# A change to a kernel

A Trainium2 kernel in Tile. Each change is traced through the code before it is run; then its result is given, and at the end why.

## The inputs

From the reference program:

~~~python
D_MODEL = 1024
BATCH = 1
SEQ = 256
DEPTH = 2
GRID_W = 64
EPS = 1e-6
NA_HEADS = 8
NA_HEAD_DIM = 64
NA_WIN_R = 8
NA_WIN_C = 16
NA_QCOLS = 16
NA_KCOLS = 2 * NA_WIN_C
GLA_HEADS = 4
GLA_DK = 64
GLA_DV = 128
GLA_GATE_RANK = 16
GLA_GATE_TAU = 16.0
GLA_CHUNK = 64
MLA_HEADS = 4
MLA_Q_RANK = 256
MLA_KV_RANK = 256
MLA_NOPE = 128
MLA_ROPE = 64
MLA_V = 128
MLA_QBLOCK = 128
ROPE_THETA = 10000.0
D_FF = 2816
N_BRANCH = 3
NA_W = NA_HEADS * NA_HEAD_DIM
GLA_QK_W = GLA_HEADS * GLA_DK
GLA_V_W = GLA_HEADS * GLA_DV
MLA_QK_HEAD = MLA_NOPE + MLA_ROPE
MLA_V_W = MLA_HEADS * MLA_V
IN_SPLITS = (NA_W, NA_W, NA_W,
             GLA_QK_W, GLA_QK_W, GLA_V_W, GLA_V_W, GLA_GATE_RANK, GLA_GATE_RANK,
             MLA_Q_RANK, MLA_KV_RANK, MLA_ROPE,
             N_BRANCH * D_MODEL)
D_IN = 6752
kernel_name = "hybrid_na_gla_mla_macaron_encoder"
~~~

The reference program's inputs, by name, type and shape:

~~~text
x: float32 [1, 256, 1024]
ffn1_norm: float32 [2, 1024]
ffn1_w1: float32 [2, 1024, 2816]
ffn1_w3: float32 [2, 1024, 2816]
ffn1_w2: float32 [2, 2816, 1024]
mix_norm: float32 [2, 1024]
w_in: float32 [2, 1024, 6752]
na_q_norm: float32 [2, 64]
na_k_norm: float32 [2, 64]
na_rpb: float32 [2, 8, 15, 31]
gla_gf_up: float32 [2, 16, 256]
gla_gf_bias: float32 [2, 256]
gla_gb_up: float32 [2, 16, 256]
gla_gb_bias: float32 [2, 256]
gla_out_norm: float32 [2, 128]
mla_cq_norm: float32 [2, 256]
mla_ckv_norm: float32 [2, 256]
mla_w_uq: float32 [2, 256, 768]
mla_w_ukv: float32 [2, 256, 1024]
mla_q_norm: float32 [2, 192]
mla_k_norm: float32 [2, 192]
w_br_na: float32 [2, 512, 1024]
w_br_gla: float32 [2, 512, 1024]
w_br_mla: float32 [2, 512, 1024]
w_out: float32 [2, 1024, 1024]
ffn2_norm: float32 [2, 1024]
ffn2_w1: float32 [2, 1024, 2816]
ffn2_w3: float32 [2, 1024, 2816]
ffn2_w2: float32 [2, 2816, 1024]
~~~

## The kernel

This version passes the check below. Parts that the changes do not touch are left out, as marked.

~~~python
import numpy as np
import concourse.bass as bass
import concourse.tile as tile
from concourse import mybir
F32 = mybir.dt.float32
F32R = mybir.dt.float32r
BF = mybir.dt.bfloat16
I32 = mybir.dt.int32
AF = mybir.ActivationFunctionType
ALU = mybir.AluOpType
AX = mybir.AxisListType
DEPTH = 2
D = 1024
SEQ = 256
DFF = 2816
NCH = DFF // 256
NB = DFF // 128
EPS = 1e-6
GATE0 = 416
GATEN = 408
SPLIT_AHEAD = 2
RAW_BUFS = 3
HL_BUFS = 4
S2_BUFS = 31
FIRST_R = 2
ROW = {}
_o = 0
for _n, _w in (("gn", 128), ("qn", 192), ("kn", 192), ("cq", 256), ("ckv", 256)):
    ROW[_n] = (_o, _o + _w)
    _o += _w
ROWN = _o
COL = {"naq": 0, "nak": 1, "gf": 2, "gb": 4}
COLN = 6
class Task:
    def __init__(self, gen, wait):
        self.gen, self.wait, self.done = gen, wait, False
def body(tc, T):
    nc = tc.nc
    from contextlib import ExitStack
    ctx = ExitStack()
    with ctx:
        ctx.enter_context(tc.manual_schedule())
        cst = ctx.enter_context(tc.tile_pool(name="cst", bufs=1))
        wp = ctx.enter_context(tc.tile_pool(name="wp", bufs=1))
        sp = ctx.enter_context(tc.tile_pool(name="sp", bufs=1))
        sm = ctx.enter_context(tc.tile_pool(name="sm", bufs=1))
        pp = ctx.enter_context(tc.tile_pool(name="pp", bufs=1, space=bass.MemoryType.PSUM))
        PE, ACT, DVE, POOL = nc.tensor, nc.scalar, nc.vector, nc.gpsimd
        def s2(shape=(128, 512), dt=F32):
            return sp.tile(list(shape), dt, name="s2", tag="s2", bufs=S2_BUFS)
        def small(n, dt=F32, tag="sm", bufs=24):
            return sm.tile([128, n], dt, name=tag, tag=tag, bufs=bufs)
        def bank(tag, bufs):
            return pp.tile([128, 512], F32, name=tag, tag=tag, bufs=bufs)
        acc_t = lambda: bank("acc", 4)
        tr_t = lambda: bank("ta", 4)
        at_t = lambda: bank("ta", 4)
        units = []
        for l in range(DEPTH):
            W = T["layers"][l]
            for c in range(NB):
                units.append((W["f1_w13"][c], 2048))
            for u in range(NCH):
                units.append((W["f1_w2"][u], 2048))
            def add(nm):
                for kh in range(2):
                    units.append((W["in_" + nm][kh], 2048))
            add("m")
            add("gr")
            add("r")
            units.append((W["uq"], 1536))
            add("nv")
            add("nq")
            units.append((W["ukv"], 2048))
            add("gv")
            add("nk")
            for j in range(2):
                units.append((W["in_qk"][j], 2048))
            for g in range(4):
                for kh in range(2):
                    units.append((W["in_g"][g, kh], 4 * GATEN))
            for h in range(2):
                for kh in range(2):
                    units.append((W["in_late"][h, kh], 2048))
            for b in ("na", "mla", "gla"):
                for h in range(2):
                    units.append((W["br_" + b][h], 2048))
            for u in range(4):
                units.append((W["out"][u], 2048))
            for c in range(NB):
                units.append((W["f2_w13"][c], 2048))
            for u in range(NCH):
                units.append((W["f2_w2"][u], 2048))
        NU = len(units)
        raws, hls = {}, {}
        st = {"dma": 0, "hi": 0, "lo": 0, "next": 0}
        def dma_to(i):
            while st["dma"] <= min(i, NU - 1):
                j = st["dma"]
                ap, F = units[j]
                r = wp.tile([128, 2048], F32, name="raw", tag="raw", bufs=RAW_BUFS)
                if j == 0:
                    for q in range(4):
                        nc.sync.dma_start(out=r[:, q * 512:q * 512 + 512], in_=ap[:, q * 512:q * 512 + 512])
                else:
                    nc.sync.dma_start(out=r[:, :F], in_=ap)
                raws[j] = r
                st["dma"] += 1
        def half(p):
            j, h = divmod(p, 2)
            F = units[j][1]
            return j, h, slice(h * F // 2, (h + 1) * F // 2)
        def emit_hi():
            j, h, sl = half(st["hi"])
            dma_to(j)
            if h == 0:
                hls[j] = wp.tile([128, 2, 2048], F32R, name="hl", tag="hl", bufs=HL_BUFS)
            ACT.activation(out=hls[j][:, 0, sl], in_=raws[j][:, sl], func=AF.Copy)
            st["hi"] += 1
        def emit_lo():
            j, h, sl = half(st["lo"])
            hl, r = hls[j], raws[j]
            DVE.tensor_tensor(out=hl[:, 1, sl], in0=r[:, sl], in1=hl[:, 0, sl].bitcast(F32), op=ALU.subtract)
            st["lo"] += 1
            if h == 1:
                del raws[j]
                dma_to(j + RAW_BUFS)
        def split_to(n):
            n = min(n, 2 * NU)
            while st["lo"] < n:
                if st["hi"] == st["lo"]:
                    emit_hi()
                emit_lo()
        def unit():
            i = st["next"]
            st["next"] += 1
            split_to(2 * i + 3)
            return hls[i]
        def fill():
            lim = 2 * min(st["next"] + SPLIT_AHEAD, NU)
            while st["lo"] < st["hi"]:
                emit_lo()
            for _ in range(2 if st["hi"] < lim - 1 else 1):
                if st["hi"] < lim:
                    emit_hi()
        tasks = []
        def step(tk):
            try:
                tk.wait = next(tk.gen) or 1
            except StopIteration:
                tk.done = True
                tasks.remove(tk)
        def tick(fill_last=False):
            if not fill_last:
                fill()
            for tk in list(tasks):
                if tk.done:
                    continue
                tk.wait -= 1
                if tk.wait <= 0:
                    step(tk)
            if fill_last:
                fill()
        def spawn(gen, wait=1):
            tk = Task(gen, wait)
            tasks.append(tk)
            return tk
        def finish(tk):
            while not tk.done:
                step(tk)
        x = cst.tile([128, 2, D], F32, name="x")
        idt = cst.tile([128, 128], F32, name="idt")
        xT = cst.tile([128, 2, 2, 8, 128], F32R, name="xT")
        gates = cst.tile([128, 2, 2048], F32, name="gates")
        rope = cst.tile([128, 2, 2, 64], F32, name="rope")
        am = cst.tile([128, 64], I32, name="am")
        aT = [cst.tile([128, 2, 2, 128], F32, name=f"aT{t}") for t in range(2)]
        gcol = cst.tile([128, 8], F32, name="gcol")
        mhalf = cst.tile([128, 16], F32, name="mhalf")
        ones = cst.tile([128, 1], F32, name="ones")
        zT = cst.tile([32, 2, 256], F32R, name="zT")
        def load_consts():
            nc.sync.dma_start(out=rope, in_=T["rope"])
            nc.sync.dma_start(out=am, in_=T["am"])
            for t in range(2):
                POOL.memset(aT[t], 0.0)
        def load_gain(ap):
            g = small(8, tag="gain", bufs=2)
            nc.sync.dma_start(out=g, in_=ap)
            return g
        params = {}
        def load_params(l):
            W = T["layers"][l]
            row = sp.tile([128, ROWN], F32, name="row", tag="row", bufs=1)
            nc.sync.dma_start(out=row, in_=W["row"].partition_broadcast(128))
            col = sp.tile([128, COLN], F32, name="col", tag="col", bufs=2)
            nc.sync.dma_start(out=col, in_=W["col"])
            gup = sp.tile([32, 512], F32, name="gup", tag="gup", bufs=1)
            nc.sync.dma_start(out=gup, in_=W["gup"])
            params[l] = (row, col, gup)
        def junk(n):
            return sp.tile([128, 512], BF, name="junk", tag="junk", bufs=1)[:, :n]
        def split_bank(ps, hi, lo, n=512):
            ACT.activation(out=hi, in_=ps, func=AF.Copy)
            DVE.tensor_tensor(out=lo, in0=ps, in1=hi.bitcast(F32), op=ALU.subtract)
        rs_x = {}
        rs_sq, rs_b, ss_x = {}, {}, {}
        def xdst(t, h):
            return [xT[:, t, w, 4 * h:4 * h + 4, :].rearrange("p k n -> p (k n)") for w in range(2)]
        def norm_task(t, h, G):
            sl = slice(h * 512, h * 512 + 512)
            if h == 0:
                ss_x[t] = small(2)
            yield 1
            ps = tr_t()
            for k in range(4):
                PE.transpose(ps[:, k * 128:(k + 1) * 128], x[:, t, h * 512 + k * 128:h * 512 + k * 128 + 128], idt)
            for k in range(4):
                kk = 4 * h + k
                ACT.activation(out=xT[:, t, 0, kk, :], in_=ps[:, k * 128:(k + 1) * 128], func=AF.Copy,
                               scale=G[:, kk:kk + 1])
            for k in range(4):
                kk = 4 * h + k
                DVE.scalar_tensor_tensor(out=xT[:, t, 1, kk, :], in0=ps[:, k * 128:(k + 1) * 128],
                                         scalar=G[:, kk:kk + 1], in1=xT[:, t, 0, kk, :].bitcast(F32),
                                         op0=ALU.mult, op1=ALU.subtract)
            ACT.activation(out=junk(512), in_=x[:, t, sl], func=AF.Square, accum_out=ss_x[t][:, h:h + 1])
            if h == 1:
                rs_tk[t] = spawn(rs_task(t))
        rs_tk = {}
        def rs_task(t):
            ss = ss_x[t]
            DVE.tensor_tensor(out=ss[:, 0:1], in0=ss[:, 0:1], in1=ss[:, 1:2], op=ALU.add)
            r = rs_x[t] = small(1)
            DVE.tensor_scalar(ss[:, 1:2], ss[:, 0:1], 1.0 / D, EPS, op0=ALU.mult, op1=ALU.add)
            POOL.tensor_tensor(out=r, in0=ss[:, 1:2], in1=mhalf[:, 0:1], op=ALU.pow)
            yield 1
            for count in (64, 256):
                q = rs_sq[t, count] = small(1)
                DVE.tensor_scalar(q, r, r, 1.0 / count, op0=ALU.mult, op1=ALU.mult)
        def rs_ready():
            for t in range(2):
                finish(rs_tk[t])
        def rs_bcast():
            rs_ready()
            ps = tr_t()
            for t in range(2):
                PE.transpose(ps[:, t * 128:t * 128 + 128], rs_x[t].to_broadcast([128, 128]), idt)
            o = rs_b["x"] = sp.tile([128, 256], F32, name="rsb", tag="rsb", bufs=1)
            ACT.activation(out=o, in_=ps[:, :256], func=AF.Copy)
        def start_first():
            POOL.memset(mhalf, -0.5)
            POOL.memset(ones, 1.0)
            ACT.activation(out=junk(1), in_=ones, func=AF.Copy)
            nc.scalar.dma_start(out=gcol, in_=T["gcol"])
            nc.gpsimd.dma_start(out=idt, in_=T["ident"])
            xr = [s2((128, 2, 256)) for _ in range(4)]
            for j in range(2):
                raws[j] = wp.tile([128, 2048], F32, name="raw", tag="raw", bufs=RAW_BUFS)
            for q in range(4):
                sl = slice(q * 512, q * 512 + 512)
                nc.sync.dma_start(out=xr[q], in_=T["xT"][:, 2 * q:2 * q + 2, :])
                nc.sync.dma_start(out=raws[0][:, sl], in_=units[0][0][:, sl])
            for p in range(2):
                sl = slice(p * 1024, p * 1024 + 1024)
                nc.sync.dma_start(out=raws[1][:, sl], in_=units[1][0][:, sl])
            st["dma"] = 2
            hl = hls[0] = wp.tile([128, 2, 2048], F32R, name="hl", tag="hl", bufs=HL_BUFS)
# ... lines 269 to 272 left out
            def part(acc, hl, ks, b):
                o = acc[b][:, :256].rearrange("p (t n) -> p t n", t=2)
                for k in ks:
                    a = k * 256 + b * 128
                    mm(o, hl[:, 0, a:a + 128], xT[:, :, 0, k, :], k == 0, False)
                    mm(o, hl[:, 0, a:a + 128], xT[:, :, 1, k, :], False, False)
                    mm(o, hl[:, 1, a:a + 128], xT[:, :, 0, k, :], False, k == 7)
            accs = [[at_t(), at_t()], [acc_t(), acc_t()]]
            raw0 = raws[0]
            for q in range(4):
                sl = slice(q * 512, q * 512 + 512)
                ks = (2 * q, 2 * q + 1)
                for k in ks:
                    ACT.activation(out=xT[:, :, 0, k, :], in_=xr[q][:, k % 2, :].rearrange("p (t n) -> p t n", t=2),
                                   func=AF.Copy, scale=gcol[:, k:k + 1])
                ACT.activation(out=hl[:, 0, sl], in_=raw0[:, sl], func=AF.Copy)
                for k in ks:
                    DVE.scalar_tensor_tensor(out=xT[:, :, 1, k, :],
                                             in0=xr[q][:, k % 2, :].rearrange("p (t n) -> p t n", t=2),
                                             scalar=gcol[:, k:k + 1], in1=xT[:, :, 0, k, :].bitcast(F32),
                                             op0=ALU.mult, op1=ALU.subtract)
                DVE.tensor_tensor(out=hl[:, 1, sl], in0=raw0[:, sl], in1=hl[:, 0, sl].bitcast(F32), op=ALU.subtract)
                for b in range(2):
                    part(accs[0], hl, ks, b)
            st["next"] = 2
            for p in range(2):
                split_to(3 + p)
                for b in range(2):
                    part(accs[1], hls[1], range(4 * p, 4 * p + 4), b)
                if p == 0:
                    split_to(4)
            split_to(6)
            for t in range(2):
                ss_x[t] = small(2)
                for h in range(2):
                    ACT.activation(out=junk(512), in_=x[:, t, h * 512:h * 512 + 512], func=AF.Square,
                                   accum_out=ss_x[t][:, h:h + 1])
            for t in range(2):
                rs_tk[t] = run(rs_task(t))
                step(rs_tk[t])
            return accs
        def X(hl, k, t):
            return xT[:, t, hl, k, :]
        def mm(out, lhsT, rhs, start, stop):
            PE.matmul(out=out, lhsT=lhsT, rhs=rhs, start=start, stop=stop, skip_group_check=True)
        def burst(acc, lh, hl, ks, t, N, start, stop, k0=0):
            n = len(ks)
            for i, k in enumerate(ks):
                a, b = (i + k0) * N, (i + k0 + 1) * N
                mm(acc, lh(0, k, t), hl[:, 0, a:b], start and i == 0, False)
                mm(acc, lh(0, k, t), hl[:, 1, a:b], False, False)
                mm(acc, lh(1, k, t), hl[:, 0, a:b], False, stop and i == n - 1)
        def run(g):
            return spawn(g)
        def drain(f, t, acc):
            g = f(t, acc)
            if g is None:
                return None
            return run(g)
        def dense8(N, evac, pre=None, between=None):
            tks = []
            if pre is not None:
                ua, ub = unit(), unit()
                for t in range(2):
                    for h in range(2):
                        finish(pre[t, h])
                    acc = acc_t()
                    burst(acc[:, :N], X, ua, range(4), t, N, True, False)
                    tick(t == 0)
                    burst(acc[:, :N], X, ub, range(4, 8), t, N, False, True)
                    tks.append(drain(evac, t, acc))
                    tick()
                return tks
            accs = [acc_t(), acc_t()]
            for kh in range(2):
                u = unit()
                for t in range(2):
                    if kh == 0 and between:
                        between(t)
                    burst(accs[t][:, :N], X, u, range(4 * kh, 4 * kh + 4), t, N, kh == 0, kh == 1)
                    if kh:
                        tks.append(drain(evac, t, accs[t]))
                    tick()
            return tks
        def wide_out(first, lhs, nu, done):
            accs = {}
            hold = []
            for u in range(nu):
                hl = unit()
                if u >= nu - 2:
                    hold.append((u, hl))
                    continue
                for t in range(2):
                    if u == 0:
                        accs[t] = (acc_t(), acc_t())
                    wide_burst(accs[t], lhs, u, hl, t, u == 0, False)
                    tick()
            for t in range(2):
                for h in range(2):
                    for u, hl in hold:
                        for kk in range(2):
                            a = kk * 1024 + h * 512
                            mm(accs[t][h], lhs(0, u, kk, t), hl[:, 0, a:a + 512], False, False)
                            mm(accs[t][h], lhs(0, u, kk, t), hl[:, 1, a:a + 512], False, False)
                            mm(accs[t][h], lhs(1, u, kk, t), hl[:, 0, a:a + 512], False, u == nu - 1 and kk == 1)
                    done(t, h, accs[t][h])
                    tick(True)
        def wide_burst(acc, lhs, u, hl, t, start, stop):
            for kk in range(2):
                s, e = start and kk == 0, stop and kk == 1
                for w in range(2):
                    for h in range(2):
                        mm(acc[h], lhs(0, u, kk, t), hl[:, w, kk * 1024 + h * 512:kk * 1024 + h * 512 + 512],
                           s and w == 0, False)
                for h in range(2):
                    mm(acc[h], lhs(1, u, kk, t), hl[:, 0, kk * 1024 + h * 512:kk * 1024 + h * 512 + 512], False, e)
        def ffn(norms, after, prefetch, first=None, out=None):
            uT = {}
            def tform(i, hl, t):
                acc = acc_t()
                burst(acc[:, :256], X, hl, range(8), t, 256, True, True)
                s = s2((128, 128))
                if not rs_tk[t].done and t not in rs_x:
                    step(rs_tk[t])
                ACT.activation(out=s, in_=acc[:, :128], func=AF.Silu, scale=rs_x[t])
                DVE.scalar_tensor_tensor(out=s, in0=acc[:, 128:256], scalar=rs_x[t], in1=s,
                                         op0=ALU.mult, op1=ALU.mult)
                return s
            def tr_task(us):
                ps = tr_t().rearrange("p (k t n) -> p k t n", k=2, t=2)
                for t in range(2):
                    for i in range(2):
                        PE.transpose(ps[:, i, t, :], us[i, t], idt)
                for i in range(2):
                    o = uT[i] = s2((128, 2, 256), F32R)
                    split_bank(ps[:, i].rearrange("p t n -> p (t n)"), o[:, 0, :], o[:, 1, :])
                return
                yield
            def fdrain(i, a, b=None):
                g = s2((128, 2, 256))
                rb = rs_b["x"]
                if b is None:
                    for j in range(2):
                        ACT.activation(out=g[:, j, :], in_=a[j][:, 256:], func=AF.Copy)
                        DVE.tensor_tensor(out=g[:, j, :], in0=a[j][:, :256], in1=g[:, j, :], op=ALU.add)
                    POOL.tensor_tensor(out=g, in0=g, in1=rb[:, None, :].to_broadcast([128, 2, 256]), op=ALU.mult)
                    yield 1
                else:
                    DVE.tensor_tensor(out=g[:, 0, :], in0=a, in1=rb, op=ALU.mult)
                    DVE.tensor_tensor(out=g[:, 1, :], in0=b, in1=rb, op=ALU.mult)
                ACT.activation(out=g[:, 0, :], in_=g[:, 0, :], func=AF.Silu)
                yield 1
                DVE.tensor_tensor(out=g[:, 0, :], in0=g[:, 0, :], in1=g[:, 1, :], op=ALU.mult)
                o = uT[i] = s2((128, 2, 256), F32R)
                ACT.activation(out=o[:, 0, :], in_=g[:, 0, :], func=AF.Copy)
                yield 1
                DVE.tensor_tensor(out=o[:, 1, :], in0=g[:, 0, :], in1=o[:, 0, :].bitcast(F32), op=ALU.subtract)
            def fform(i):
                hl = unit()
                acc = [(at_t() if first is not None and i == 3 else acc_t()) for _ in range(2)]
                for b in range(2):
                    o = acc[b].rearrange("p (w t n) -> p w t n", w=2, t=2)
                    for k in range(8):
                        a = k * 256 + b * 128
                        both = xT[:, :, :, k, :].rearrange("p t w n -> p w t n")
                        mm(o, hl[:, 0, a:a + 128], both, k == 0, False)
                        mm(o[:, 0], hl[:, 1, a:a + 128], xT[:, :, 0, k, :], False, k == 7)
                    if b == 0:
                        tick()
                if i == (FIRST_R if first is not None else 2):
                    rs_bcast()
                    if first is not None:
                        for j in range(2):
                            drains[j] = run(fdrain(j, first[j][0][:, :256], first[j][1][:, :256]))
                        for j, a in held:
                            drains[j] = run(fdrain(j, a))
                if "x" in rs_b:
                    drains[i] = run(fdrain(i, acc))
                else:
                    held.append((i, acc))
                tick()
            us, drains, held = {}, {}, []
            if first is None:
                h2 = [unit(), unit()]
                for t in range(2):
                    finish(norms[t, 0])
                    finish(norms[t, 1])
                    for i in range(2):
                        us[i, t] = tform(i, h2[i], t)
                        tick(t == 0)
                utr = spawn(tr_task(us), 2)
            for i in range(2, NB):
                fform(i)
                if i == 4:
                    prefetch()
                    if first is not None:
                        load_consts()
                    if first is None:
                        finish(utr)
            def lhs(hl, u, kk, t):
                if 2 * u + kk in drains:
                    finish(drains.pop(2 * u + kk))
                return uT[2 * u + kk][:, hl, t * 128:t * 128 + 128]
            def done(t, h, acc):
                w = 512 if out is None else 256
                for a in range(0, 512, w):
                    sl = slice(h * 512 + a, h * 512 + a + w)
                    DVE.scalar_tensor_tensor(out=x[:, t, sl], in0=acc[:, a:a + w], scalar=0.5, in1=x[:, t, sl],
                                             op0=ALU.mult, op1=ALU.add)
                    if out is not None:
                        nc.sync.dma_start(out=out[t * 128:(t + 1) * 128, sl], in_=x[:, t, sl])
                if out is None:
                    after(t, h)
            wide_out(True, lhs, NCH, done)
        def mixer(l, norms, after, prefetch):
            W = T["layers"][l]
            row, col, gup = params.pop(l)
            R = {k: row[:, a:b] for k, (a, b) in ROW.items()}
            gqk_na = small(1)
            DVE.scalar_tensor_tensor(out=gqk_na, in0=col[:, 0:1], scalar=0.125, in1=col[:, 1:2],
                                     op0=ALU.mult, op1=ALU.mult)
            sg, cn, rl, nqk, nav, gvt, ssr = {}, {}, {}, {}, {}, {}, {}
            def pow_(ss, n):
                r = small(n)
                POOL.tensor_tensor(out=r[:, :n], in0=ss[:, :n], in1=mhalf[:, :n], op=ALU.pow)
                return r
            def mean(ss, n, count, t=None):
                DVE.tensor_scalar(ss[:, :n], ss[:, :n], 1.0 / count if t is None else rs_sq[t, count], EPS,
                                  op0=ALU.mult, op1=ALU.add)
            def ev_gr(t, acc):
                s = sg[t] = s2()
                ACT.activation(out=s, in_=acc, func=AF.Silu, scale=rs_x[t])
                POOL.tensor_tensor(out=s.rearrange("p (h v) -> p h v", h=4),
                                   in0=s.rearrange("p (h v) -> p h v", h=4),
                                   in1=R["gn"][:, None, :].to_broadcast([128, 4, 128]), op=ALU.mult)
            def ev_m(t, acc):
                ss = small(2)
                for j in range(2):
                    ACT.activation(out=junk(256), in_=acc[:, j * 256:j * 256 + 256], func=AF.Square,
                                   accum_out=ss[:, j:j + 1])
                mean(ss, 2, 256, t)
# ... lines 514 to 516 left out
                c = cn[t] = s2()
                for j, nm in enumerate(("cq", "ckv")):
                    sl = slice(j * 256, j * 256 + 256)
                    DVE.scalar_tensor_tensor(out=c[:, sl], in0=acc[:, sl], scalar=r[:, j:j + 1], in1=R[nm],
                                             op0=ALU.mult, op1=ALU.mult)
            cT = {}
            def c_task(deps):
                for d in deps:
                    finish(d)
                yield 1
                for j in range(2):
                    ps = tr_t().rearrange("p (k t n) -> p k t n", k=2, t=2)
                    for t in range(2):
                        for k in range(2):
                            PE.transpose(ps[:, k, t, :], cn[t][:, j * 256 + k * 128:j * 256 + k * 128 + 128], idt)
                    hi, lo = s2(dt=F32R), s2(dt=F32R)
                    split_bank(ps.rearrange("p k t n -> p (k t n)"), hi, lo)
                    cT[j] = (hi, lo)
                    yield 1
            def ev_r(t, acc):
                r = rl[t] = small(96, tag="rl", bufs=2)
                DVE.tensor_scalar(r, acc[:, :96], rs_x[t], None, op0=ALU.mult)
                ACT.activation(out=gates[:, t, :GATE0], in_=acc[:, 96:512], func=AF.Copy, scale=rs_x[t])
                ssr[t] = small(1)
                ACT.activation(out=junk(64), in_=r[:, :64], func=AF.Square, accum_out=ssr[t])
            def ev_g(g):
                def f(t, acc):
                    a = GATE0 + g * GATEN
                    ACT.activation(out=gates[:, t, a:a + GATEN], in_=acc[:, :GATEN], func=AF.Copy, scale=rs_x[t])
                return f
# ... lines 547 to 561 left out
            def ev_copy(dst):
                def f(t, acc):
                    dst[t] = s2()
                    ACT.activation(out=dst[t], in_=acc, func=AF.Copy, scale=rs_x[t])
                return f
            def ev_v(t, acc):
                v = s2()
                ACT.activation(out=v, in_=acc, func=AF.Copy, scale=rs_x[t])
                yield 3
                for j in range(4):
                    if t == 0:
                        nav[j] = s2()
                    k0 = min(max(16 * j - 8, 0), 32)
                    for r in range(2):
                        nc.sync.dma_start(out=nav[j][64 * t + 32 * r:64 * t + 32 * r + 32, :],
                                            in_=v[64 * r + k0:64 * r + k0 + 32, :])
            yT = {}
            def normalise(P, sums):
                rs = small(2)
                DVE.reciprocal(rs, sums)
                for t in range(2):
                    (POOL if t else DVE).tensor_scalar(P[:, t, :], P[:, t, :], rs[:, t:t + 1], None, op0=ALU.mult)
            def p_trans(P):
                ps = tr_t().rearrange("p (b t n) -> p b t n", b=2, t=2)
                for t in range(2):
                    for b in range(2):
                        PE.transpose(ps[:, b, t, :], P[:, t, b * 128:b * 128 + 128], idt)
                hi, lo = s2((128, 2, 256), F32R), s2((128, 2, 256), F32R)
                split_bank(ps.rearrange("p b t n -> p b (t n)"), hi, lo)
                return hi, lo
            def ysplit(ps, key, j):
                hi, lo = s2(dt=F32R), s2(dt=F32R)
                split_bank(ps, hi, lo)
                yT[key, j] = (hi, lo)
            def four(src, base):
                ps = tr_t().rearrange("p (k t n) -> p k t n", k=2, t=2)
                for t in range(2):
                    for k in range(2):
                        a = base + k * 128
                        PE.transpose(ps[:, k, t, :], src[t][:, a:a + 128], idt)
                return ps.rearrange("p k t n -> p k (t n)")
            naT = {}
            def na_tr(nm, deps):
                for d in deps:
                    finish(d)
                yield 1
                for j in range(2):
                    ps = four([nqk[nm, 0], nqk[nm, 1]], j * 256)
                    o = naT[nm, j] = s2((128, 2, 256))
                    if nm == "q":
                        ACT.activation(out=o.rearrange("p k (c r) -> p k r c", r=4),
                                       in_=ps.rearrange("p k (r c) -> p k r c", r=4), func=AF.Copy, scale=gqk_na)
                    else:
                        DVE.tensor_copy(o, ps)
                    yield 1
            def na_chain(deps):
                for d in deps:
                    finish(d)
                bias = {}
                def bias_load(p):
                    if p < 4:
                        bias[p] = s2((128, 2, 2, 128))
                        nc.sync.dma_start(out=bias[p], in_=W["bias"][p])
# ... lines 625 to 627 left out
                for i in range(4 + 2):
                    if i < 4:
                        bias_load(i + 1)
                        q, k = naT["q", i // 2], naT["k", i // 2]
                        ps = [at_t()[:, :256].rearrange("p (g n) -> p g n", g=2) for _ in range(2)]
                        for g in range(2):
                            for s in range(2):
                                r = slice(s * 64, s * 64 + 64)
                                for jj in range(2):
                                    j = 2 * g + jj
                                    k0 = min(max(16 * j - 8, 0), 32)
                                    kj = k[r, i % 2, :].rearrange("p (r c) -> p r c", r=4)[:, :, k0:k0 + 32]
                                    o = ps[s][jj * 64:jj * 64 + 64, g, :].rearrange("p (r c) -> p r c", r=4)
                                    mm(o, q[r, i % 2, j * 64:j * 64 + 64], kj, True, True)
                        m, sm_ = small(4), small(4)
                        P = s2((128, 2, 2, 128))
                        Ps[i], sums[i] = P, sm_
                        b = bias.pop(i)
                        for s in range(2):
                            for g in range(2):
# ... lines 648 to 651 left out
                        for s in range(2):
                            for g in range(2):
                                e = slice(2 * s + g, 2 * s + g + 1)
                                ACT.activation(out=P[:, s, g, :], in_=P[:, s, g, :], func=AF.Exp,
                                               bias=m[:, e], accum_out=sm_[:, e])
                    yield 1
                    if i >= 2:
                        p = i - 2
                        ps = at_t()
                        PT = PTs.pop(p)
                        for j in range(4):
                            for s in range(2):
                                h = 2 * p + s
                                o = ps[s * 64:s * 64 + 64, :256].rearrange("p (r c) -> p c r", r=4)
                                mm(o[:, 16 * j:16 * j + 16, :], nav[j][:, h * 64:h * 64 + 64],
                                   PT[:, s, j // 2, (j % 2) * 64:(j % 2) * 64 + 64], True, True)
                        if p % 2 == 0:
                            yT["na", p // 2] = (s2(dt=F32R), s2(dt=F32R))
                        hi, lo = yT["na", p // 2]
                        sl = slice((p % 2) * 256, (p % 2) * 256 + 256)
                        split_bank(ps[:, :256], hi[:, sl], lo[:, sl])
                    if i < 4:
                        rs = small(4)
                        DVE.reciprocal(rs, sums[i])
                        P4 = Ps[i].rearrange("p s g n -> p (s g) n")
                        POOL.tensor_tensor(out=P4, in0=P4, in1=rs[:, :, None].to_broadcast([128, 4, 128]), op=ALU.mult)
                    if 1 <= i < 5:
                        P = Ps.pop(i - 1)
                        ps = tr_t().rearrange("p (s g n) -> p s g n", s=2, g=2)
                        for s in range(2):
                            for g in range(2):
                                PE.transpose(ps[:, s, g, :], P[:, s, g, :], idt)
                        PT = PTs[i - 1] = s2((128, 2, 2, 128))
                        if i % 2:
                            ACT.activation(out=PT, in_=ps, func=AF.Copy)
                        else:
                            DVE.tensor_copy(PT, ps)
                    yield 1
            mq, mk, mv, mr = {}, {}, {}, {}
            def ev_uq(t, accs):
                ss = small(4)
                for h in range(4):
                    a = accs[h // 2]
                    ACT.activation(out=junk(192), in_=a[:, (h % 2) * 192:(h % 2) * 192 + 192], func=AF.Square,
                                   accum_out=ss[:, h:h + 1])
# ... lines 697 to 701 left out
                for h in range(4):
                    a, o = accs[h // 2], (h % 2) * 192
                    DVE.scalar_tensor_tensor(out=mq[t][:, h * 128:h * 128 + 128], in0=a[:, o:o + 128],
                                             scalar=r[:, h:h + 1], in1=R["qn"][:, :128], op0=ALU.mult, op1=ALU.mult)
                    DVE.scalar_tensor_tensor(out=mr[t][:, h, :], in0=a[:, o + 128:o + 192],
                                             scalar=r[:, h:h + 1], in1=R["qn"][:, 128:], op0=ALU.mult, op1=ALU.mult)
            def ev_ukv(t, accs):
                ss = small(4)
                for h in range(4):
                    a = accs[h // 2]
                    ACT.activation(out=junk(128), in_=a[:, (h % 2) * 256:(h % 2) * 256 + 128], func=AF.Square,
                                   accum_out=ss[:, h:h + 1])
# ... lines 714 to 717 left out
                for j in range(2):
                    v = accs[j].rearrange("p (h n) -> p h n", h=2)[:, :, 128:]
                    vh, vl = (a.rearrange("p (h n) -> p h n", h=4)[:, 2 * j:2 * j + 2, :] for a in mv[t])
                    ACT.activation(out=vh, in_=v, func=AF.Copy)
# ... lines 722 to 724 left out
                for h in range(4):
                    a, o = accs[h // 2], (h % 2) * 256
                    DVE.scalar_tensor_tensor(out=mk[t][:, h * 128:h * 128 + 128], in0=a[:, o:o + 128],
                                             scalar=r[:, h:h + 1], in1=R["kn"][:, :128], op0=ALU.mult, op1=ALU.mult)
                    DVE.scalar_tensor_tensor(out=mr[t][:, 4 + h, :], in0=rl[t][:, :64],
                                             scalar=r[:, h:h + 1], in1=R["kn"][:, 128:], op0=ALU.mult, op1=ALU.mult)
            def up_proj(j, N, ev, tks):
                hl = unit()
                def go(t):
                    accs = [at_t(), at_t()]
                    for c in range(2):
                        acc = accs[c]
                        for k in range(2):
                            a, b = k * 2 * N + c * N, k * 2 * N + c * N + N
# ... lines 739 to 742 left out
                            mm(acc[:, :N], xl, hl[:, 0, a:b], False, k == 1)
                    tks.append(drain(ev, t, accs))
                    tick()
                return go
            mT = {}
            def mla_chain(deps):
                for d in deps:
                    finish(d)
                tms = []
                for t in range(2):
                    r8 = mr[t]
                    tm = s2((128, 8, 64))
                    tms.append(tm)
                    sn = rope[:, t, 1, :]
                    POOL.tensor_tensor(out=tm[:, :, :32], in0=r8[:, :, 32:],
                                       in1=sn[:, None, :32].to_broadcast([128, 8, 32]), op=ALU.mult)
                    POOL.tensor_tensor(out=tm[:, :, 32:], in0=r8[:, :, :32],
                                       in1=sn[:, None, 32:].to_broadcast([128, 8, 32]), op=ALU.mult)
                yield 1
# ... lines 762 to 773 left out
                for nm in ("q", "k"):
                    ps = four(mrf, 0 if nm == "q" else 256)
                    hi, lo = mT[nm, "r"] = s2((128, 2, 256), F32R), s2((128, 2, 256), F32R)
                    split_bank(ps, hi, lo)
# ... lines 778 to 780 left out
                for i in range(2 + 2):
                    if i < 2:
# ... lines 783 to 802 left out
                        for s in range(2):
                            h = 2 * i + s
                            P = Ps[h] = s2((128, 2, 256))
# ... lines 806 to 810 left out
                    if i >= 2:
                        p = i - 2
                        ps = at_t().rearrange("p (k n) -> p k n", k=2)
                        for s in range(2):
                            h = 2 * p + s
                            PT = PTs.pop(h)
# ... lines 817 to 888 left out
            def gla_chain(deps):
# ... lines 890 to 922 left out
                S = {}
# ... lines 924 to 1018 left out
            def sig_task():
                for q in range(4):
                    for t in range(2):
                        sl = slice(q * 512, q * 512 + 512)
                        ACT.activation(out=gates[:, t, sl], in_=gates[:, t, sl], func=AF.Sigmoid)
                        yield 1
            sig_tk = spawn(sig_task())
            late = {}
            def ev_late(h):
                def f(t, acc):
                    late[h, t] = s2()
                    ACT.activation(out=late[h, t], in_=acc, func=AF.Sigmoid, scale=rs_x[t])
                return f
# ... lines 1032 to 1056 left out
            def mix_task(h, t):
                m = mixed.pop((h, t))
                ps = tr_t()
                for k in range(4):
                    PE.transpose(ps[:, k * 128:k * 128 + 128], m[:, k * 128:k * 128 + 128], idt)
                split_bank(ps, *xdst(t, h))
                return
                yield
# ... lines 1065 to 1069 left out
            branch(2, "gla")
            def lhs(hl, u, kk, t):
                finish(mt[u // 2, t])
                return X(hl, 2 * u + kk, t)
            def done(t, h, acc):
                sl = slice(h * 512, h * 512 + 512)
                DVE.tensor_tensor(out=x[:, t, sl], in0=acc, in1=x[:, t, sl], op=ALU.add)
                after(t, h)
            wide_out(True, lhs, 4, done)
        def spawner(ap, into, params_of=None):
            G = []
            def f(t, h):
                into[t, h] = spawn(norm_task(t, h, G[0]), 1)
            def prefetch():
                G.append(load_gain(ap))
                if params_of is not None:
                    load_params(params_of)
            return f, prefetch
        first = start_first()
        n = None
        for l in range(DEPTH):
            W = T["layers"][l]
# ... lines 1092 to 1099 left out
def _tok(a):
    return np.ascontiguousarray(a)
def _k4(w):
    n = w.shape[1]
    return _tok(w.reshape(2, 4, 128, n).transpose(0, 2, 1, 3).reshape(2, 128, 4 * n))
def _kt(w, kk):
    k, n = w.shape
    return _tok(w.reshape(k // (128 * kk), kk, 128, n).transpose(0, 2, 1, 3).reshape(k // (128 * kk), 128, kk * n))
def _rel_index():
    j, q, p = np.arange(4)[:, None, None], np.arange(64)[:, None], np.arange(128)
    r, c = q % 4, 16 * j + q // 4
    k0 = np.clip(16 * j - 8, 0, 32)
    kr, kc = p // 32, k0 + p % 32
    c0 = np.clip(c - 8, 0, 48)
    ok = (kc >= c0) & (kc < c0 + 16)
    dr = np.broadcast_to(kr - r + 7, ok.shape)
    dc = np.clip(kc - c + 15, 0, 30)
    return dr, dc, ok
def _rope():
    half = 32
    import jax
    import jax.numpy as jnp
    with jax.default_device(jax.devices("cpu")[0]):
        inv = 10000.0 ** (-jnp.arange(half, dtype=jnp.float32) / half)
        ang = jnp.arange(SEQ, dtype=jnp.float32)[:, None] * inv[None, :]
        cos, sin = np.asarray(jnp.cos(ang)), np.asarray(jnp.sin(ang))
    a = np.stack([np.concatenate([cos, cos], 1), np.concatenate([-sin, sin], 1)], 1)
    return _tok(a.reshape(2, 128, 2, 64).transpose(1, 0, 2, 3)).astype(np.float32)
def layout(inp):
    A = {}
# ... lines 1130 to 1137 left out
    for l in range(DEPTH):
# ... lines 1139 to 1172 left out
        col[:, 0] = np.tile(inp["na_q_norm"][l], 2)
        col[:, 1] = np.tile(inp["na_k_norm"][l], 2)
# ... lines 1175 to 1184 left out
_OUTS = [((1, SEQ, D), "float32")]
def kernel(**inputs):
# ... lines 1187 to 1190 left out
    T = {"layers": [{} for _ in range(DEPTH)]}
    for name, a in arrays.items():
        ap = nc.dram_tensor("in_" + name, a.shape, mybir.dt.from_np(a.dtype), kind="ExternalInput").ap()
# ... lines 1194 to 1197 left out
    T["out"] = nc.dram_tensor("out_x", (SEQ, D), F32, kind="ExternalOutput").ap()
# ... lines 1199 to 1203 left out
~~~

## The check

Each version is built for the chip and then run in the instruction-level simulator with its race detector on. The run must end, and the outputs must be finite and agree with the reference within bounds. A version can fail by a data race, a semaphore race, a deadlock, NaN or inf, wrong values, a read of memory that it has not written, or a refusal by the build. The simulator fills memory that was never written with NaN and refuses most reads of bytes that still belong to an earlier tile. Tile gives a tile its slot at its first write; tiles of one tag take their slots in the order in which the code first writes them, while other ready work may be reordered; a deadlock over slots is found when the kernel is built.

## Change 1, to the kernel above

~~~diff
--- before.py
+++ after.py
@@ -22,7 +22,6 @@
 RAW_BUFS = 3
 HL_BUFS = 4
 S2_BUFS = 31
-FIRST_R = 2
 ROW = {}
 _o = 0
 for _n, _w in (("gn", 128), ("qn", 192), ("kn", 192), ("cq", 256), ("ckv", 256)):
@@ -314,7 +313,36 @@
         def X(hl, k, t):
             return xT[:, t, hl, k, :]
         def mm(out, lhsT, rhs, start, stop):
-            PE.matmul(out=out, lhsT=lhsT, rhs=rhs, start=start, stop=stop, skip_group_check=True)
+            return PE.matmul(out=out, lhsT=lhsT, rhs=rhs, start=start, stop=stop, skip_group_check=True).ins
+        HALF = (slice(0, 64), slice(64, 128))
+        SYNC = mybir.DependencyInfo(mybir.DependencyClass.Sync, mybir.DependencyReason.DATA)
+        def duo(P, Q, between=None):
+            flat = [[(run, i) for run in R for i in range(len(run[1]))] for R in (P, Q)]
+            assert len(flat[0]) == len(flat[1]) and len(P) == len(Q) == 2
+            last, come = {}, set()
+            def half(run, i, r, second):
+                bank, ops, start, stop = run
+                out, lhsT, rhs = ops[i]
+                ins = mm(out, lhsT[HALF[r]], rhs[HALF[r]], start and not second and i == 0,
+                         stop and second and i == len(ops) - 1)
+                if i == 0:
+                    other = last.get((bank, 1 - r)) or left.get((bank, 1 - r))
+                    if other is not None:
+                        tc.add_manual_dep(ins, other, SYNC, reason="the other row tile's matmuls into this bank")
+                if i == len(ops) - 1:
+                    last[bank, r] = ins.name
+            for second in (False, True):
+                for a, b in zip(*(flat[::-1] if second else flat)):
+                    half(*a, 0, second)
+                    half(*b, 1, second)
+                if not second and between is not None:
+                    between()
+            for (bank, r), name in last.items():
+                left.pop((bank, r), None)
+            for R, r in ((P, 1), (Q, 0)):
+                for run in R:
+                    left[run[0], r] = last[run[0], r]
+        left = {}
         def burst(acc, lh, hl, ks, t, N, start, stop, k0=0):
             n = len(ks)
             for i, k in enumerate(ks):
@@ -362,11 +390,11 @@
                 if u >= nu - 2:
                     hold.append((u, hl))
                     continue
-                for t in range(2):
-                    if u == 0:
+                if u == 0:
+                    for t in range(2):
                         accs[t] = (acc_t(), acc_t())
-                    wide_burst(accs[t], lhs, u, hl, t, u == 0, False)
-                    tick()
+                duo(*(wide_runs(accs[t], lhs, u, hl, t, u) for t in range(2)), between=tick)
+                tick()
             for t in range(2):
                 for h in range(2):
                     for u, hl in hold:
@@ -377,15 +405,16 @@
                             mm(accs[t][h], lhs(1, u, kk, t), hl[:, 0, a:a + 512], False, u == nu - 1 and kk == 1)
                     done(t, h, accs[t][h])
                     tick(True)
-        def wide_burst(acc, lhs, u, hl, t, start, stop):
-            for kk in range(2):
-                s, e = start and kk == 0, stop and kk == 1
-                for w in range(2):
-                    for h in range(2):
-                        mm(acc[h], lhs(0, u, kk, t), hl[:, w, kk * 1024 + h * 512:kk * 1024 + h * 512 + 512],
-                           s and w == 0, False)
-                for h in range(2):
-                    mm(acc[h], lhs(1, u, kk, t), hl[:, 0, kk * 1024 + h * 512:kk * 1024 + h * 512 + 512], False, e)
+        def wide_runs(acc, lhs, u, hl, t, n):
+            runs = []
+            for h in range(2):
+                ops = []
+                for kk in range(2):
+                    sl = slice(kk * 1024 + h * 512, kk * 1024 + h * 512 + 512)
+                    for x_, w_ in ((0, 0), (0, 1), (1, 0)):
+                        ops.append((acc[h], lhs(x_, u, kk, t), hl[:, w_, sl]))
+                runs.append((acc[h].tensor.name, ops, u == 0, False))
+            return runs
         def ffn(norms, after, prefetch, first=None, out=None):
             uT = {}
             def tform(i, hl, t):
@@ -428,30 +457,31 @@
                 yield 1
                 DVE.tensor_tensor(out=o[:, 1, :], in0=g[:, 0, :], in1=o[:, 0, :].bitcast(F32), op=ALU.subtract)
             def fform(i):
-                hl = unit()
-                acc = [(at_t() if first is not None and i == 3 else acc_t()) for _ in range(2)]
-                for b in range(2):
-                    o = acc[b].rearrange("p (w t n) -> p w t n", w=2, t=2)
-                    for k in range(8):
-                        a = k * 256 + b * 128
-                        both = xT[:, :, :, k, :].rearrange("p t w n -> p w t n")
-                        mm(o, hl[:, 0, a:a + 128], both, k == 0, False)
-                        mm(o[:, 0], hl[:, 1, a:a + 128], xT[:, :, 0, k, :], False, k == 7)
-                    if b == 0:
-                        tick()
-                if i == (FIRST_R if first is not None else 2):
+                runs, accs = [], []
+                for j in (i, i + 1):
+                    hl = unit()
+                    acc = [(at_t() if first is not None and j == 3 else acc_t()) for _ in range(2)]
+                    accs.append(acc)
+                    runs.append([])
+                    for b in range(2):
+                        o = acc[b].rearrange("p (w t n) -> p w t n", w=2, t=2)
+                        ops = []
+                        for k in range(8):
+                            a = k * 256 + b * 128
+                            both = xT[:, :, :, k, :].rearrange("p t w n -> p w t n")
+                            ops.append((o, hl[:, 0, a:a + 128], both))
+                            ops.append((o[:, 0], hl[:, 1, a:a + 128], xT[:, :, 0, k, :]))
+                        runs[-1].append((acc[b].tensor.name, ops, True, True))
+                duo(*runs, between=tick)
+                if i == 2:
                     rs_bcast()
                     if first is not None:
                         for j in range(2):
                             drains[j] = run(fdrain(j, first[j][0][:, :256], first[j][1][:, :256]))
-                        for j, a in held:
-                            drains[j] = run(fdrain(j, a))
-                if "x" in rs_b:
-                    drains[i] = run(fdrain(i, acc))
-                else:
-                    held.append((i, acc))
+                for j in range(2):
+                    drains[i + j] = run(fdrain(i + j, accs[j]))
                 tick()
-            us, drains, held = {}, {}, []
+            us, drains = {}, {}
             if first is None:
                 h2 = [unit(), unit()]
                 for t in range(2):
@@ -461,7 +491,7 @@
                         us[i, t] = tform(i, h2[i], t)
                         tick(t == 0)
                 utr = spawn(tr_task(us), 2)
-            for i in range(2, NB):
+            for i in range(2, NB, 2):
                 fform(i)
                 if i == 4:
                     prefetch()
~~~

### Trace

1. The diff, hunk by hunk.
- `FIRST_R = 2` is removed.
- `mm` returns `PE.matmul(...).ins`. `duo` is new: it cuts each K=128 product into two 64-row halves, alternates P and Q over the row tiles, and adds manual Sync edges kept in `last` and `left`.
- `wide_out` calls `duo` over t=0,1 for u below nu-2, on four "acc" banks.
- `wide_burst` becomes `wide_runs`, which only lists operands.
- `fform` takes two units at a time: two `unit()` calls, four PSUM tiles ("acc", or "ta" for j==3 when `first` is given), one `duo`, then `rs_bcast` at i==2, then the drains. `held` goes.
- The loop becomes `range(2, NB, 2)`.

2. Arithmetic of `duo`. In the first pass P uses `HALF[0]` and Q uses `HALF[1]`. In the second pass `flat[::-1]` swaps them, so Q uses rows 0-63 and P rows 64-127. Each operand pair is therefore summed over all 128 rows. `start and not second and i == 0` puts start on the first matmul of a bank only, and the second pass adds onto it. For `fform` each run has 16 operands. Operand 0 is the full `o` (512 columns) with start, and the later `o[:, 0]` matmuls add into columns 0-255, whose bits are then set. The numbers agree with the old loop, which ran the same operands in the same order.

3. Can two row tiles meet in one bank? The Trainium skill's PSUM page says that different row tiles must not write one bank at the same time. In the first pass P's banks are written by tile 0 only and Q's by tile 1 only. At the second pass, P's run 0, i==0, r=1 finds `last.get((bank, 0))`, the name of the first pass's last matmul into that bank, and adds a Sync edge. Q does likewise with r=0. Across u in `wide_out`, `left[run[0], r]` holds P at r=1 and Q at r=0, and the next first pass looks up `left.get((bank, 1 - r))`: P at r=0 finds key 1, Q at r=1 finds key 0. The edges cover each swap. The matmuls named are all emitted earlier. Whether `tensor.name` is unique per tile is not shown. A shared name would make the lookups name other earlier matmuls, still never a later one. The held units' full-height matmuls follow the half-height ones without an added edge; the skill does not say how a full tile behaves behind a half one, so nothing is claimed there.

4. Operand legality. `lhsT[HALF[r]]` starts at partition 0 or 64, and `rhs` starts at the same one, which suits a row tile. `hl` and `xT` are F32R as before. The existing `mm(o, q[r, ...], kj, ...)` in `na_chain` has the same 64-row form. The names `half`, `bank` and `run` inside `duo` are local. `left` is bound before any call. NB = 22, so i runs 2, 4, ..., 20 and j reaches 21. i==4 still occurs, so `prefetch()` runs.

5. Do the "hl" slots hold? With units u and u+1 taken, `split_to(2 * i + 3)` on the second touches the first half of u+2. In the middle `tick`, `lim = 2 * min(st["next"] + SPLIT_AHEAD, NU)` with next = u+2 allows units up to u+3. The live set is u, u+1, u+2, u+3, which is four, and HL_BUFS = 4. Units u+2 and u+3 take the slots of u-2 and u-1, whose matmuls all stand earlier. No wait there points forward.

6. Do the "acc" slots hold in a middle trip, say i = 10? Four acc tiles are written. After `duo`, `run(fdrain(...))` spawns two tasks with wait 1, and the closing `tick()` steps both. The first step of each reads all of `a[j]`, up to the first `yield 1`. So the next trip's four tiles wait only on reads already issued. This closes for i ≥ 4.

7. The first trip with `first`, i = 2, has other tiles live. `start_first` makes `accs = [[at_t(), at_t()], [acc_t(), acc_t()]]` and returns it. `tr_t` and `at_t` are both `bank("ta", 4)`. So on entry "ta" holds 2 of 4 and "acc" 2 of 4, all unread. Nothing in the printed part of `start_first` reads them; their only printed readers are the `fdrain(j, first[j][0][:, :256], ...)` calls.
- j = 2 takes two `acc_t()`: acc is now 4 of 4.
- j = 3 takes two tiles by `at_t() if first is not None and j == 3`: ta is now 4 of 4.
- `duo(*runs, between=tick)` writes all four. This happens before `rs_bcast()`.

8. Then `if i == 2: rs_bcast()` runs. It does `ps = tr_t()` and `PE.transpose(ps[:, ...], rs_x[t]..., idt)`, so a fifth "ta" tile is first written here. Which release can give it a slot?
- `first[0]`'s two tiles are released by `fdrain(0, ...)`, whose reads are `DVE.tensor_tensor(out=g[:, 0, :], in0=a, in1=rb, ...)` and the same with b. `rb` is `rs_b["x"]`, the tile written by `ACT.activation(out=o, in_=ps[:, :256], ...)`. That needs `ps`, which is the tile without a slot.
- j = 3's two tiles are released by `fdrain(3, accs[1])`, spawned after the drains of 0, 1 and 2. Its reads are an ACT copy and a DVE add into `g`.

9. Could the second route break the circle, since the copy and the add in `fdrain(3)` do not themselves use `rb`? In the code's order the ACT copy stands behind `rs_bcast`'s ACT copy of `ps`, and the DVE add behind `fdrain(0)`'s multiply by `rb`; both queues are in order and `manual_schedule()` is entered. Were work reordered, `g` is an "s2" tile, and tiles of a tag are first written in code order. `fdrain(0)`'s `g` comes earlier and its first write is the multiply by `rb`. So `fdrain(3)`'s `g` cannot be written before `rb` exists. This route also ends at `ps`.

10. Does the old code have the same cycle? There, i = 2 was a trip of its own: only two acc tiles were written, and `rs_bcast` at FIRST_R = 2 took the third of four "ta" slots. The drains of `first` were then spawned, and stepped by the trip's closing tick before `fform(3)` took its `at_t()` pair. Pairing 2 with 3 moves the `at_t()` pair in front of `rs_bcast`. The middle `tick` offers no relief: the `first` drains are not yet spawned then.

11. Left-out lines: the call that passes `first` to `ffn`, and part of `start_first`, are not printed. But `first = start_first()` and the branch `first is not None` have no other evident purpose. The later layers, with `first` None, put j = 3 on "acc": four tiles there. `rs_bcast` then needs a "ta" slot with at most the transposes of `tr_task` and the norm tasks before it, each read by work already queued. That part is not the trouble.

12. Weighing. The row-tile edges, the sums and the hl slots hold on the printed lines. The fault met first lies in the very first `fform`: five "ta" tiles for four banks, with every release depending on the fifth. It does not depend on timing, and a slot cycle is found when the kernel is built. The forecast is a deadlock over PSUM slots at `rs_bcast`.

Verdict before the run: it deadlocks (chance of passing: 4 in 100).

### Result

The version deadlocked.

~~~text
DeadlockException: Deadlock detected!
Tile raw_455 (needed by I-456, InstDMACopy from kernel.py::105) is waiting for a slot of tag 'raw' (without tag= or offset=, a tile's tag is its name) of pool 'wp' (bufs=3); all of that tag's slots are held by raw_249, raw_276, raw_428.
Tile ta_422 (needed by I-423, InstMatmult from kernel.py::247) is waiting for a slot of tag 'ta' (without tag= or offset=, a tile's tag is its name) of pool 'pp' (bufs=4); all of that tag's slots are held by ta_111, ta_112, ta_281, ta_282.
If the tiles on a line above must be live at the same time, raise bufs= for their tag or give some of them another tag.
  line 1229, in kernel: with tile.TileContext(nc) as tc:
~~~

## Trying a fix

Step 8 found it: `ta_422` is the `ps` of `rs_bcast`, `ta_111` and `ta_112` are `first[0]`, `ta_281` and `ta_282` are j = 3's pair. The `raw_455` wait follows from it. A repair can read `first[0]` before that pair is written.

~~~diff
--- before.py
+++ after.py
@@ -458,4 +458,9 @@
                 DVE.tensor_tensor(out=o[:, 1, :], in0=g[:, 0, :], in1=o[:, 0, :].bitcast(F32), op=ALU.subtract)
             def fform(i):
+                if i == 2 and first is not None:
+                    rs_bcast()
+                    for j in range(2):
+                        drains[j] = run(fdrain(j, first[j][0][:, :256], first[j][1][:, :256]))
+                    tick()
                 runs, accs = [], []
                 for j in (i, i + 1):
@@ -474,9 +479,6 @@
                         runs[-1].append((acc[b].tensor.name, ops, True, True))
                 duo(*runs, between=tick)
-                if i == 2:
+                if i == 2 and first is None:
                     rs_bcast()
-                    if first is not None:
-                        for j in range(2):
-                            drains[j] = run(fdrain(j, first[j][0][:, :256], first[j][1][:, :256]))
                 for j in range(2):
                     drains[i + j] = run(fdrain(i + j, accs[j]))
~~~

`rs_bcast` now takes the third "ta" slot, and the added `tick()` issues every read of `first` before the pair's four tiles, so those wait only on earlier work. That tick fills "hl" to unit 3 at most, the fourth slot. The row-tile pairing stays. The main risk is a fault the deadlock hid: the manual edges, or full-height matmuls behind half-height ones in `wide_out`. Chance of passing: 70 in 100.

The patched version failed with a data race.

~~~text
PsumBankConflict: PSUM bank conflict (core 0): PE WRITE(ta_302) and the earlier PE WRITE(ta_302) both use PSUM bank 1, partitions 0-31, and nothing orders them: the earlier instruction is PE instruction #130 and engine PE is only synchronized with PE instructions through #98. PSUM collision: two Tensor Engine matmuls from different row tiles (stationary operands at SBUF partitions 64 and 0, tiling mode 64x128) write the same PSUM bank quadrant (partitions 0-127 and 0-127) without ordering. The PE array runs different row tiles of one tiling mode concurrently; on trn2 this is NRT error 1004 (PSUM_COLLISION) at 4 or more fp32 columns per matmul and silently wrong sums at 1-2 columns. Order the two with a semaphore wait, or put them on different banks. (neuron-cc's scheduler fences such pairs, in a pass concourse does not run; Tile serializes the accesses to each PSUM bank.)
[cut]
~~~

### A second try, on top of the first

The slot deadlock is gone, and a race it hid shows; the message is cut. `start_first` issues 96 printed matmuls and `rs_bcast` 2 transposes, so counting from one, `duo` starts at #99. The first pass alternates P and Q, so #130 is operand 15 of Q's run 0, from partition 64. The unordered write to `ta_302` is then likely #163, which opens the second pass from partition 0. It carries the edge that `add_manual_dep` names, yet PE is synchronized only through #98: the same-engine edge gave no wait, so step 3 fails. A repair needs a real wait or an explicit drain at every swap of row tiles, `wide_out`'s later units included. Having ACT read each bank after each run supplies it: the read waits for PE, and the next write waits for ACT. Separate banks would exceed eight.

~~~diff
--- before.py
+++ after.py
@@ -316,20 +316,14 @@
             return PE.matmul(out=out, lhsT=lhsT, rhs=rhs, start=start, stop=stop, skip_group_check=True).ins
         HALF = (slice(0, 64), slice(64, 128))
-        SYNC = mybir.DependencyInfo(mybir.DependencyClass.Sync, mybir.DependencyReason.DATA)
         def duo(P, Q, between=None):
             flat = [[(run, i) for run in R for i in range(len(run[1]))] for R in (P, Q)]
             assert len(flat[0]) == len(flat[1]) and len(P) == len(Q) == 2
-            last, come = {}, set()
             def half(run, i, r, second):
                 bank, ops, start, stop = run
                 out, lhsT, rhs = ops[i]
-                ins = mm(out, lhsT[HALF[r]], rhs[HALF[r]], start and not second and i == 0,
-                         stop and second and i == len(ops) - 1)
-                if i == 0:
-                    other = last.get((bank, 1 - r)) or left.get((bank, 1 - r))
-                    if other is not None:
-                        tc.add_manual_dep(ins, other, SYNC, reason="the other row tile's matmuls into this bank")
+                mm(out, lhsT[HALF[r]], rhs[HALF[r]], start and not second and i == 0,
+                   stop and second and i == len(ops) - 1)
                 if i == len(ops) - 1:
-                    last[bank, r] = ins.name
+                    ACT.activation(out=junk(1), in_=bank[:, :1], func=AF.Copy)
             for second in (False, True):
                 for a, b in zip(*(flat[::-1] if second else flat)):
@@ -338,10 +332,4 @@
                 if not second and between is not None:
                     between()
-            for (bank, r), name in last.items():
-                left.pop((bank, r), None)
-            for R, r in ((P, 1), (Q, 0)):
-                for run in R:
-                    left[run[0], r] = last[run[0], r]
-        left = {}
         def burst(acc, lh, hl, ks, t, N, start, stop, k0=0):
             n = len(ks)
@@ -414,5 +402,5 @@
                     for x_, w_ in ((0, 0), (0, 1), (1, 0)):
                         ops.append((acc[h], lhs(x_, u, kk, t), hl[:, w_, sl]))
-                runs.append((acc[h].tensor.name, ops, u == 0, False))
+                runs.append((acc[h], ops, u == 0, False))
             return runs
         def ffn(norms, after, prefetch, first=None, out=None):
@@ -477,5 +465,5 @@
                             ops.append((o, hl[:, 0, a:a + 128], both))
                             ops.append((o[:, 0], hl[:, 1, a:a + 128], xT[:, :, 0, k, :]))
-                        runs[-1].append((acc[b].tensor.name, ops, True, True))
+                        runs[-1].append((acc[b], ops, True, True))
                 duo(*runs, between=tick)
                 if i == 2 and first is None:
~~~

Each run's last matmul writes column 0, so the ACT read waits for it; the opposite row tile's first matmul adds into that column and must wait for the read. PE thereby becomes synchronized with its own earlier writes, as it already was through #98. The held full-height matmuls are covered too. All new waits point backwards, and `junk` stays on ACT. The risks are a refusal of a read inside an unfinished group and a later fault still hidden. Chance of passing: 80 in 100.

The patched version passed the check.

The run confirms both repairs together; the patched version was not run on a chip. The race is cured by real waits, and the pairing stays. In the first trip the transposes of `rs_bcast` now stand in front of the pair's matmuls on PE. The ACT reads after the second pass in `fform` are surplus, since the drains read those banks. The count that puts the start of `duo` at #99 takes the left-out lines 269 to 272 to issue nothing on PE; the #98 of the message fits that.

## Why change 1 failed

By the check's text a tile takes its slot at its first write, so a tile that frees others must be written while its tag still has a slot. Before the change, i = 2 was a trip of its own: `rs_bcast` took the third "ta" slot, and the closing `tick()` stepped the drains of `first` before i = 3 asked for two.

The second fault is one of order. By the PSUM page of the Trainium skill, different row tiles may not write one bank at the same time. Queue order alone does not keep them apart, and Tile adds nothing to it between two TensorE accesses to one bank of one tile. A relay through another engine does: its read waits for the first writer, and the next writer waits for that read. The old loops were safe because each product was one full-height matmul.

On a chip. The build stops while the instructions are being ordered, so no program exists and nothing reaches a chip.

The trace in hindsight. Steps 7 to 9 decided the first run and hold; step 10 correctly found the old order.

The "raw" line of the first message was not forecast; step 5 counted "hl" only. Step 11 rested on the left-out call that passes `first` to `ffn`; the two held pairs support it.

Step 3 read the edges in the code as waits in the program: "The edges cover each swap." The second run shows that the first such swap had none, so step 12's "The row-tile edges ... hold" goes too. The deadlock hid this, because the build stopped before any race could be seen. The full-height matmuls that step 3 left open follow an ACT read in the patched version, which passed.

To carry over. When two loop trips are merged into one, recount each PSUM tag at every allocation that used to fall between them. Check whether the release of the held tiles needs a result made in a tile of that same tag. Where two row tiles share a bank, look for a wait that really reaches the program: a recorded edge between two instructions of one engine is not proof of one.
